# A change to a kernel

A Trainium2 kernel in raw Bass. Each change is traced through the code before it is run; then its result is given, and at the end why.

## The inputs

From the reference program:

~~~python
D_MODEL = 1024
BATCH = 1
SEQ = 256
DEPTH = 1
N_META = 16
S5_GROUP = 16
S5_GROUPS = 32
S5_WIDTH = S5_GROUP * S5_GROUPS
S5_STATE = 64
DT_MIN = 0.001
DT_MAX = 0.1
HG_HEADS = 4
HG_HEAD_DIM = 128
HG_WIDTH = HG_HEADS * HG_HEAD_DIM
CHUNK = 64
N_BRANCH = 2
IN_WIDTH = S5_WIDTH + 4 * HG_WIDTH + N_BRANCH * D_MODEL
IN_SPLITS = (S5_WIDTH, S5_WIDTH + HG_WIDTH, S5_WIDTH + 2 * HG_WIDTH,
             S5_WIDTH + 3 * HG_WIDTH, S5_WIDTH + 4 * HG_WIDTH)
N_EXPERTS = 32
TOP_K = 4
D_EXPERT = D_MODEL
SWIGLU_ALPHA = 1.702
SWIGLU_LIMIT = 7.0
MOE_BLOCK = 256
EPS = 1e-6
kernel_name = "hybrid_s5_hgrn2_moe_meta"
~~~

The reference program's inputs, by name, type and shape:

~~~text
x: float32 [1, 256, 1024]
meta_tokens: float32 [16, 1024]
norm1_gain: float32 [1, 1024]
w_in: float32 [1, 1024, 4608]
s5_lambda_re: float32 [1, 32, 64]
s5_lambda_im: float32 [1, 32, 64]
s5_log_dt: float32 [1, 32]
s5_b_re: float32 [1, 32, 64, 16]
s5_b_im: float32 [1, 32, 64, 16]
s5_c_re: float32 [1, 32, 16, 64]
s5_c_im: float32 [1, 32, 16, 64]
s5_d: float32 [1, 32, 16]
s5_w_glu: float32 [1, 512, 512]
hgrn_lb_logits: float32 [2, 512]
hgrn_norm_gain: float32 [1, 512]
w_branch_s5: float32 [1, 512, 1024]
w_branch_hgrn: float32 [1, 512, 1024]
w_out: float32 [1, 1024, 1024]
norm2_gain: float32 [1, 1024]
w_router: float32 [1, 1024, 32]
b_router: float32 [1, 32]
w_gate_up: float32 [1, 32, 1024, 2048]
b_gate_up: float32 [1, 32, 2048]
w_down: float32 [1, 32, 1024, 1024]
b_down: float32 [1, 32, 1024]
final_norm_gain: float32 [1024]
~~~

## The kernel

This version passes the check below. Parts that the changes do not touch are left out, as marked.

~~~python
from contextlib import ExitStack
import numpy as np
import concourse.bass as bass
from concourse import mybir
# ... lines 5 to 10 stand in the diff
P = 128
META, SEQ = 16, 256
TOK = META + SEQ
D = 1024
KD = D // P
# ... lines 16 to 20 left out
TT = SEQ // P
E = 32
TOPK = 4
SLOTS = 64
EXTRA = 20
ITEMS = E + EXTRA
# ... lines 27 to 30 left out
HEAD, ROUND = 2, 5
# ... lines 32 to 39 left out
C_ID, C_TRI, C_MASK = 0, P, 2 * P
C_T = C_MASK + len(LEVELS) * 64
C_IE = C_T + TOK
C_IS = C_IE + E
# ... lines 44 to 47 left out
C_ALL = C_SEL + META
def shape_constants():
# ... lines 50 to 53 left out
    for n, m in enumerate(LEVELS):
# ... lines 55 to 57 left out
        c[:, C_MASK + 64 * n:C_MASK + 64 * (n + 1)] = same & left
    c[:, C_T:C_T + TOK] = np.arange(TOK)
    c[:, C_IE:C_IE + E] = np.arange(E)
    c[:, C_IS:C_IS + SLOTS] = np.arange(SLOTS)
# ... lines 62 to 68 left out
def build(nc, a, out):
    with ExitStack() as ctx:
        def sb(name, shape, dt=F32):
            return ctx.enter_context(nc.sbuf_tensor(name, shape, dt))
        def sem(name):
            return ctx.enter_context(nc.semaphore(name))
        ringf = sb("ring", [P, RING * PC])
        cst = sb("cst", [P, C_ALL])
# ... lines 77 to 85 stand in the diff
        zero_c = sb("zero_c", [P, 4])
        rout = sb("rout", [P, 1400])
        ix = sb("ix", [P, TT, 8], U32)
        idx = sb("idx", [1, ITEMS + 5], I32)
        def at(t, lo, *dims):
            n = int(np.prod(dims))
            v = t[:, lo:lo + n]
            if len(dims) == 1:
                return v
            names = "abcd"[:len(dims)]
            return v.rearrange("p (%s) -> p %s" % (" ".join(names), " ".join(names)),
                               **{k: d for k, d in zip(names, dims)})
        gatesf, w_mix = mixed[:, 0:2 * KD * SEQ], mixed[:, 2 * KD * SEQ:14336]
        gates = gatesf.rearrange("p (a b) -> p a b", a=2 * KD)
        BEYOND = 6144
        def home(place, n=1):
            if HOME[place] < RING:
# ... lines 103 to 108 stand in the diff
        iota_e = cst[:, C_IE:C_IE + E]
        iota_s = cst[:, C_IS:C_IS + SLOTS]
        L0 = 6 * PC
        xnT = at(ringf, L0, KD, TOK)
# ... lines 113 to 115 left out
        v_a = at(ringf, L1, TT, W5)
        ogT = at(ringf, L1 + 1024, KW, SEQ)
        blk = at(ringf, L1 + 2048, 4, 4, P)
        win = [at(ringf, s * 4096, KD, 512) for s in range(2)]
        qT = at(ringf, 2 * PC, KW, SEQ)
# ... lines 121 to 133 left out
        xre = [at(ringf, H0 + i * SEQ, SEQ) for i in range(8)]
# ... lines 135 to 158 left out
        sg = at(ringf, M0 + 8720, KW, SEQ)
        osg = at(ringf, M0 + 9744, KW, SEQ)
# ... lines 161 to 166 left out
        yh = at(w_mix, 0, KW, SEQ)
        orn = at(w_mix, 1024, 1024)
        w_out = at(ringf, 0, KD, D)
        mrg = at(ringf, L0, KD, SEQ)
# ... lines 171 to 173 left out
        x2 = at(mixed, 0, TT, D)
        sumT = at(mixed, 2048, KD, SEQ)
        squares = at(mixed, 2048, D)
        gt = at(mixed, 2048, 512)
# ... lines 178 to 184 stand in the diff
        xgS = at(mixed, 5120, 512)
        brt = mixed[:, 5120:5120 + E]
        ysl = at(mixed, 5632, 512)
# ... lines 188 to 194 stand in the diff
        ps = [banks[i // 2][:, 512 * (i % 2):512 * (i % 2) + 512] for i in range(8)]
        lg, ex, mask = ([rout[:, 64 * j + 32 * t:64 * j + 32 * t + E] for t in range(TT)] for j in range(3))
        mx = [rout[:, 320 + 8 * t:328 + 8 * t] for t in range(TT)]
        nmx = [rout[:, 336 + t:337 + t] for t in range(TT)]
        den = [rout[:, 338 + t:339 + t] for t in range(TT)]
        ixf = [rout[:, 340 + 4 * t:344 + 4 * t] for t in range(TT)]
# ... lines 201 to 204 left out
        oh_all = rout[:, 480:480 + ITEMS + 2]
# ... lines 206 to 208 left out
        slT = rout[0:E, 640:640 + SEQ]
        wtT = rout[0:E, 896:896 + SEQ]
        islot = at(rout, 1152, TT, ITEMS + 2)
        iwt = at(rout, 1264, TT, ITEMS + 2)
        slot, wt = ([table[:, t, 0:E] for t in range(TT)] for table in (islot, iwt))
        s = {}
        for n in """consts xload0 xload1 meta rows ident_in gain1_in gain1_turned gain1_ready s5rows bload cload glu_w branch5_w branchh_w out_w expert_rows
                    router_w router_b lastgain win0 win0_rest win1 out_stored
                    ones_set u_moved xs_ready turned_x xnT_ready turned_m
                    rows_turned s5rows_turned s5cols_ready s5r_exp s5r_ang s5r_sin s5r_v
# ... lines 219 to 224 left out
                    x2_ready logit_mm logits_in exped mask_ready
                    rank_mm slot_ready tr_mm cnt_ready start_mm oh_ready item_mm idx_ready
                    rms_out pcol_in inv_m xm_ready ohb_used mixed sum_turned sumT_ready wrt_ready inv_ready count_ready og_used first_picks
# ... lines 228 to 234 stand in the diff
        win_d = a["w_in"].rearrange("l (k p) n -> p (l k) n", p=P)
        gu_d = a["w_gate_up"].rearrange("l e (i p u j) n -> p (l e i) u (j n)", i=UP // 2, p=P, u=2)
# ... lines 237 to 246 left out
        def load_piece(q, e, r, i=None):
            i, place = r % PIECES if i is None else i, r % PLACES
            if i < UP:
                q.dma_start(home(place).rearrange("p (a n) -> p a n", a=1), gu_d[:, bass.ds(e * (UP // 2) + i // 2, 1), i % 2, :])\
                    .then_inc(landed[place], 16)
            else:
                q.dma_start(home(place).rearrange("p (a n) -> p a n", a=1), dn_d[:, bass.ds(e, 1), i - UP, :])\
                    .then_inc(landed[place], 16)
        def load_pair(q, e, r):
            i, place = r % PIECES, r % PLACES
            src = gu2_d[:, bass.ds(e * (UP // 2) + i // 2, 1), :] if i < UP else dn2_d[:, bass.ds(e, 1), :]
# ... lines 258 to 260 left out
        BEFORE_LAST = HEAD + ROUND - 2
# ... lines 262 to 282 left out
        def _(sp):
            for t in range(TT):
                sp.dma_start(x[:, t, :], x_d[:, t, :]).then_inc(s["xload%d" % t], 16)
            for n in range(NG):
# ... lines 287 to 289 left out
                if n == 0:
                    sp.dma_start(win[0][:, :, 0:256], win_d[:, :, g * 512:g * 512 + 256]).then_inc(s["win0"], 16)
                    sp.dma_start(win[0][:, :, 256:512], win_d[:, :, g * 512 + 256:(g + 1) * 512]).then_inc(s["win0_rest"], 16)
                    sp.dma_start(cst[:, P:C_ALL], a["shape_consts"][:, P:C_ALL]).then_inc(s["consts"], 16)
                else:
                    sp.dma_start(win[n % 2], win_d[:, :, g * 512:(g + 1) * 512]).then_inc(s["win%d" % (n % 2)], 16)
                if n == 0:
                    sp.dma_start(bre, a["s5_b_re"].rearrange("l (i g) p h -> (g p) (l i) h", g=2)).then_inc(s["bload"], 16)
                    sp.dma_start(bim, a["s5_b_im"].rearrange("l (i g) p h -> (g p) (l i) h", g=2)).then_inc(s["bload"], 16)
                    sp.dma_start(cn[:, 0], a["s5_c_re"].rearrange("l (t g) h p -> (g h) (l t) p", t=4)).then_inc(s["cload"], 16)
# ... lines 300 to 305 stand in the diff
                    sp.dma_start(w_bh, a["w_branch_hgrn"].rearrange("l (k p) n -> p (l k) n", p=P)).then_inc(s["branchh_w"], 16)
            sp.wait_ge(s["proj"], len(PROJ))
# ... lines 308 to 315 left out
            for r in (3, 4):
                load_piece(sp, 0, r)
# ... lines 318 to 328 stand in the diff
                sp.dma_start(ysl[SLOTS * h:SLOTS * h + E, :],
                             a["b_down"].rearrange("l e n -> (l e) n")[:, 512 * h:512 * h + 512]).then_inc(s["down_bias"], 16)
# ... lines 331 to 338 left out
            def load_last_two(q):
                for n, (j, i) in enumerate(LAST_SLOTS):
                    r = BEFORE_LAST * PIECES + n
                    if i in (0, UP):
                        e = sp.value_load(idx[0:1, bass.ds(q * ROUND + BEFORE_LAST + j, 1)], min_val=0, max_val=E - 1)
                    sp.wait_ge(s["piece_used"], q * (ROUND * PIECES) + (r - PLACES + 1))
                    load_piece(sp, e, r, i)
            def load_more(q, lo, hi, last=False):
                e = None
                for r in range(lo, hi):
                    if e is None or r % PIECES == 0:
                        e = sp.value_load(idx[0:1, bass.ds(q * ROUND + r // PIECES, 1)], min_val=0, max_val=E - 1)
# ... lines 351 to 359 left out
            load_more(last_round, PLACES, BEFORE_LAST * PIECES, True)
            load_last_two(last_round)
            sp.wait_ge(s["piece_used"], rounds * (ROUND * PIECES) + (HEAD * PIECES - PLACES + 1))
            sp.dma_start(fgain, a["final_norm_gain"].rearrange("(o n) -> o n", o=1).to_broadcast([P, D])).then_inc(s["lastgain"], 16)
            for t in range(TT):
                for b in range(2):
                    hs = slice(512 * b, 512 * b + 512)
                    sp.wait_ge(s["w_last"], 2 * t + b + 1)
                    sp.dma_start(out.rearrange("b (t p) d -> p (b t) d", p=P)[:, t, hs], x2[:, t, hs]).then_inc(s["out_stored"], 16)
            sp.wait_ge(s["out_stored"], 16 * 2 * TT)
        @block.gpsimd
        def _(pool):
            nc.gpsimd.memset(ones[:, :], 1.0).then_inc(s["ones_set"], 1)
            pr = lambda n, k: a[n].rearrange("l (k p) -> (l k) p", p=P)
            pool.dma_start(xm[:, :], a["meta_tokens"]).then_inc(s["meta"], 16)
# ... lines 375 to 381 stand in the diff
                if m:
# ... lines 383 to 388 stand in the diff
            def link(ins):
                n_ach[0] += 1
                ins.then_inc(s["ach"], 1)
                act.wait_ge(s["ach"], n_ach[0])
            def f(o, i, fn, **k):
# ... lines 394 to 400 stand in the diff
                act.wait_ge(s["var_in"], n)
                f(v, v, ACT.Sqrt).then_inc(s["root_out"], 1)
# ... lines 403 to 405 left out
            act.wait_ge(s["var_in"], 1)
            mean_root(small[:, 4:5], P).then_inc(s["root_out"], 1)
            act.wait_ge(s["xload1"], 16)
            link(f(xsq[1], x[:, 1, :], ACT.Square, accum_out=small[:, 5:6]))
            mean_root(small[:, 5:6], P).then_inc(s["root_out"], 1)
            act.wait_ge(s["meta"], 16)
            link(f(xmn, xm[:, :], ACT.Square, accum_out=small[0:META, 8:9]))
            mean_root(small[0:META, 8:9], META).then_inc(s["root_out"], 1)
            act.wait_ge(s["s5rows"], 48)
            f(s5r[:, 2, :].rearrange("p (g n) -> p g n", g=2), small[0:ST, 0:2].unsqueeze(2).to_broadcast([ST, 2, 64]), ACT.Exp)\
# ... lines 416 to 418 left out
            for k in range(4, KD):
# ... lines 420 to 441 left out
            def proj_copy(dst, rows=P):
# ... lines 443 to 445 left out
                f(dst, ps[n % 2][0:rows, 0:dst.free_size()], ACT.Copy).then_inc(s["proj_free"], 1)
            dsts = [uT[:, m, :] for m in range(4)]
            dsts += [kT[:, m, :] for m in range(4)] + [qT[:, m, :] for m in range(4)]
            dsts += [v_a[:, 0, :], v_a[:, 1, :], v_parts] + [ogT[:, 0, :], (v_m[:, :], META)]
            dsts += [ogT[:, m, :] for m in range(1, 4)]
# ... lines 451 to 456 stand in the diff
            act.wait_ge(s["s5cols_ready"], 1)
# ... lines 458 to 463 left out
            for c in range(2):
                for g in range(2):
                    last = f(cz[:, c, :, g * 64:(g + 1) * 64], cn[:, c], ACT.Identity,
                             scale=cst[:, C_GC + 2 * c + g:C_GC + 2 * c + g + 1])
            last.then_inc(s["c_ready"], 1)
            next_proj()
            for i in range(ST):
# ... lines 471 to 488 left out
                if i == ST - 2:
                    act.wait_ge(s["acol"], 1)
# ... lines 491 to 539 left out
            def lay_sum(n, t, lo, hi, bank):
                act.wait_ge(s["sum_turned"], n)
                f(sumT[:, lo:hi, t * P:(t + 1) * P], ps[bank][:, 0:(hi - lo) * P].rearrange("p (a n) -> p a n", a=hi - lo), ACT.Copy)\
                    .then_inc(s["sumT_ready"], 1)
            def normed(t):
                act.wait_ge(s["inv_ready"], t + 1)
                f(x2[:, t, :], x[:, t, :], ACT.Identity, scale=small[:, 34 + t:35 + t]).then_inc(s["x2_ready"], 1)
# ... lines 547 to 555 left out
            act.wait_ge(s["logits_in"], TT)
            for t in range(TT):
                f(ex[t], lg[t], ACT.Exp, bias=nmx[t]).then_inc(s["exped"], 1)
            nc.scalar.preload_act_table(ACT.Sigmoid)
            def lay_gathered(w, bank):
# ... lines 561 to 570 stand in the diff
                lay_gathered(w + 1, 2)
                combine_parts(w + 1)
                act.wait_ge(s["piece_used"], (w + 1) * PIECES)
                f(ysl, ps[2][:, :], ACT.Copy).then_inc(s["ysl_ready"], 1)
# ... lines 575 to 578 left out
            last_item = act.value_load(idx[0:1, ITEMS + 1:ITEMS + 2], min_val=E - 1, max_val=ITEMS - 1)
            before_last = act.value_load(idx[0:1, ITEMS + 4:ITEMS + 5], min_val=E - 2, max_val=ITEMS - 2)
            with act.Fori(2, before_last) as w:
                one_item(w)
            act.wait_ge(s["gate_in"], last_item)
            f(sgm, gt, ACT.Sigmoid, scale=1.702).then_inc(s["gate_sg"], 1)
            lay_gathered(last_item, 2)
            act.wait_ge(s["gate_in"], n_items)
            f(sgm, gt, ACT.Sigmoid, scale=1.702).then_inc(s["gate_sg"], 1)
            nc.scalar.preload_act_table(ACT.Sqrt)
            combine_parts(last_item)
            act.wait_ge(s["piece_used"], last_item * PIECES + UP)
            f(ysl, ps[2][:, :], ACT.Copy).then_inc(s["ysl_ready"], 1)
            combine_parts(n_items)
            act.wait_ge(s["piece_used"], n_items * PIECES)
            f(ysl, ps[2][:, :], ACT.Copy).then_inc(s["ysl_ready"], 1)
            for t in range(TT):
                act.wait_ge(s[("comb0", "comb1")[t]], n_items + 1)
                link(f(squares, banks[3 - t][:, :], ACT.Square, accum_out=small[:, 40 + t:41 + t]))
                f(small[:, 40 + t:41 + t], small[:, 40 + t:41 + t], ACT.Sqrt, scale=1.0 / D, bias=zero_c[:, 2:3])\
                    .then_inc(s["root_out"], 1)
        @block.tensor
        def _(pe):
            def mm(o, l, r, start, stop):
                return nc.tensor.matmul(o, l, r, start=start, stop=stop, skip_group_check=True)
            def tr(o, i, n=P):
                return nc.tensor.transpose(o, i, ident[0:n, 0:n])
            def keep_warm(n, bank=2):
                for _ in range(n):
                    mm(ps[bank][:, 0:P], ones[:, :], ones[:, :], True, True)
            pe.wait_ge(s["ones_set"], 1)
# ... lines 610 to 616 stand in the diff
                    last = tr(ps[2 * t + k // 4][:, (k % 4) * P:(k % 4 + 1) * P], xs[t][:, k * P:(k + 1) * P])
                last.then_inc(s["turned_x"], 1)
                keep_warm(3 - t, 7)
            pe.wait_ge(s["xm_ready"], 1)
            for k in range(KD):
                last = tr(ps[5][:, k * META:(k + 1) * META], xmn[:, k * P:(k + 1) * P], META)
# ... lines 623 to 625 left out
            for j in range(3):
                last = tr(ps[4][:, j * ST:(j + 1) * ST], s5r[:, j, :], ST)
            last.then_inc(s["s5rows_turned"], 1)
            keep_warm(7, 7)
            n_proj = [0]
            def proj_tile(n, m):
                q = n_proj[0]
                n_proj[0] += 1
                if (n, m) == SUM_PARTS:
                    pe.wait_ge(s["proj_free"], PROJ.index((V_GROUP, 2)) + 1)
                    mm(ps[q % 2][0:META, :], cst[:, C_SEL:C_SEL + META], v_parts, True, True).then_inc(s["proj"], 1)
# ... lines 637 to 656 left out
            def bu(p):
# ... lines 658 to 660 left out
                for c in range(2):
                    for j in range(2):
                        i = 2 * p + j
                        r = 32 * ((i + 2 * c) % 4)
                        last = mm(ps[2 + 2 * j + c][:, 0:TOK], blk[r:r + 32, c, i // 4, :], (uT, uR)[c][r:r + 32, i // 4, :],
                                  True, True)
                last.then_inc(s["bu"], 1)
            def y_of(t):
# ... lines 669 to 671 left out
                for c in range(2):
                    for j in range(4):
                        r = 32 * j
                        o = ps[6 + t // 2][r:r + 32, (t % 2) * SEQ:(t % 2 + 1) * SEQ]
                        last = mm(o, blk[:, 2 + c, t, r:r + 32], (xre, xim)[c][(4 * t + j) % 8], c == 0, c == 1)
# ... lines 677 to 681 left out
            pe.wait_ge(s["xnT_ready"], 2)
            project()
# ... lines 684 to 692 stand in the diff
            pe.wait_ge(s["bz_ready"], 1)
            for c in range(2):
                for t in range(4):
                    last = tr(ps[2 + c][:, t * P:(t + 1) * P], bz[:, c, t, :])
# ... lines 697 to 702 left out
            for c in range(2):
                for t in range(4):
                    last = tr(ps[6 + c][:, t * P:(t + 1) * P], cz[:, c, t, :])
# ... lines 706 to 793 left out
            for b in range(2):
                mm(ps[6 + b][:, :], ones[:, :], o2[:, 512 * b:512 * b + 512], True, True).then_inc(s["ms_mm"], 1)
            for m in range(2, KD):
# ... lines 797 to 799 left out
            for m in range(KD):
                branch(1, m)
            def times_w_out(t, lo, hi, bank):
                for k in range(KD):
                    if t == 0 and lo == 0 and k % 2 == 0:
                        pe.wait_ge(s["mrg_ready"], k // 2 + 1)
                    last = mm(ps[bank][:, 0:hi - lo], mrg[:, k, t * P:(t + 1) * P], w_out[:, k, lo:hi], k == 0, k == KD - 1)
                last.then_inc(s["wo_mm"], 1)
            def turn_sum(n, t, lo, hi, bank):
                pe.wait_ge(s["mixed"], n)
                for k in range(lo, hi):
                    last = tr(ps[bank][:, (k - lo) * P:(k - lo + 1) * P], x[:, t, k * P:(k + 1) * P])
                last.then_inc(s["sum_turned"], 1)
            def logits(t, lo, hi, ready):
                pe.wait_ge(s["sumT_ready"], ready)
                for k in range(lo, hi):
                    last = mm(ps[(1, 5)[t]][:, 0:E], sumT[:, k, t * P:(t + 1) * P], wrt[:, k, :], k == 0, k == KD - 1)
# ... lines 817 to 824 stand in the diff
                    last = mm(ps[6][SLOTS * h:SLOTS * (h + 1), :], pick[:, t, :], x2[:, t, 512 * h:512 * h + 512],
                              t == 0, t == TT - 1)
                return last
# ... lines 828 to 843 left out
            mm(ps[1][:, 64:64 + E], tri, mask[0], True, True).then_inc(s["rank_mm"], 1)
            logits(1, 4, 6, 4)
            logits(1, 6, 8, 5).then_inc(s["logit_mm"], 1)
# ... lines 847 to 866 stand in the diff
                mm(ps[2][0:E, 0:1], tri[0:E, 0:E], cx, True, True)
                mm(ps[2][0:1, 1:2], ones[0:E, 0:1], cx, True, True).then_inc(s["start_mm"], 1)
            def slots_in_rows():
                pe.wait_ge(s["slot_ready"], 1)
                pe.wait_ge(s["count_ready"], 1)
                for t in range(TT):
                    tr(ps[2][0:E, t * P:(t + 1) * P], slot[t])
                    last = tr(ps[2][0:E, (2 + t) * P:(3 + t) * P], wt[t])
                last.then_inc(s["tr_mm"], 1)
            def further_items():
                pe.wait_ge(s["oh_ready"], 1)
                pe.wait_ge(s["ysl_ready"], 3)
                further = oh[:, E:ITEMS]
                for t in range(TT):
                    o = ps[2][:, P * t:P * (t + 1)]
                    mm(o[:, 0:EXTRA], slT[:, t * P:(t + 1) * P], further, True, False)
                    mm(o[:, 0:EXTRA], neg, ohc, False, True)
                    mm(o[:, 64:64 + EXTRA], wtT[:, t * P:(t + 1) * P], further, True, True)
# ... lines 885 to 890 stand in the diff
                                  t == 0, t == TT - 1)
                last.then_inc(s["gathered"], 1)
            def turn_gathered(w, bank):
                pe.wait_ge(s["xgs_ready"], w + 1)
# ... lines 895 to 904 stand in the diff
                pe.wait_ge(s["ysl_ready"], w + 1)
                for t, sm in ((0, "comb0"), (1, "comb1")):
                    for b in range(2):
                        hs = slice(SLOTS * b, SLOTS * (b + 1))
                        last = mm(ps[(6, 4)[t] + b][:, :], ctr[hs, t * P:(t + 1) * P], ysl[hs, :], first, True)
                    last.then_inc(s[sm], 1)
            turn_gathered(0, 7)
            def add_tokens(t, b):
                mm(ps[(6, 4)[t] + b][:, :], ident, x[:, t, 512 * b:512 * b + 512], False, True)
# ... lines 914 to 919 left out
            def gate_up(m, w, q=None, last=False):
# ... lines 921 to 926 stand in the diff
                    piece = landed_piece(m, i, q, last).rearrange("p (j b c h x) -> p j b h c x", j=2, b=2, h=2, x=8)
                    for j in range(2):
                        for b in range(2):
                            for h in range(2):
                                end = mm(ps[b][SLOTS * h:SLOTS * (h + 1), :], xgT[:, i % 2, j, i // 2, :], piece[:, j, b, h, :, :],
# ... lines 932 to 941 left out
            def turn_h(w):
                pe.wait_ge(s["h_done"], w + 1)
# ... lines 944 to 950 stand in the diff
                    for c in range(4):
                        for h in range(2):
# ... lines 953 to 986 stand in the diff
            n_rounds = pe.value_load(idx[0:1, ITEMS + 2:ITEMS + 3], min_val=(E - HEAD) // ROUND, max_val=(ITEMS - HEAD) // ROUND)
# ... lines 988 to 991 left out
            for m in range(HEAD, BEFORE_LAST):
# ... lines 993 to 996 left out
        def _(dve):
            n_dch = [0]
            V = nc.vector
            def link(ins):
                n_dch[0] += 1
                ins.then_inc(s["dch"], 1)
                dve.wait_ge(s["dch"], n_dch[0])
            def tt(o, i0, i1, op):
                return V.tensor_tensor(out=o, in0=i0, in1=i1, op=op)
            def ts(o, i, s1, s2, op0, op1=None):
                return V.tensor_scalar(o, i, s1, s2, op0, op1) if op1 is not None else V.tensor_scalar(o, i, s1, None, op0)
            def stt(o, i0, sc, i1, op0, op1):
                return V.scalar_tensor_tensor(out=o, in0=i0, scalar=sc, in1=i1, op0=op0, op1=op1)
            def wide(col, n):
                return col.unsqueeze(2).to_broadcast([col.shape[0], col.shape[1], n])
            MU, AD, SU = ALU.mult, ALU.add, ALU.subtract
# ... lines 1013 to 1016 left out
            def scaled(n, v, inv, dst, src):
                dve.wait_ge(s["root_out"], n)
# ... lines 1019 to 1025 left out
            V.tensor_tensor_reduce(xsq[0], x[:, 0, :], x[:, 0, :], 1.0, 0.0, MU, AD, small[:, 4:5]).then_inc(s["var_in"], 1)
            scaled(1, small[:, 4:5], small[:, 6:7], xs[0], x[:, 0, :]).then_inc(s["xs_ready"], 1)
            dve.wait_ge(s["gain1_turned"], 1)
# ... lines 1029 to 1053 left out
            ts(turn, turn, -0.5, None, ALU.max).then_inc(s["s5r_ang"], 1)
# ... lines 1055 to 1073 left out
            dve.wait_ge(s["rows_turned"], 1)
            V.tensor_copy(pcol[:, 8:40], ps[6][:, 8:40]).then_inc(s["pcol_in"], 1)
            dve.wait_ge(s["s5cols_ready"], 1)
            def mark(ins):
                n_dch[0] += 1
                ins.then_inc(s["dch"], 1)
                return n_dch[0]
            def after(n):
                dve.wait_ge(s["dch"], n)
# ... lines 1083 to 1105 left out
            tt(small[:, 16:20], pcol[:, 20:24], pcol[:, 16:20], SU).then_inc(s["acol"], 1)
# ... lines 1107 to 1253 left out
            def merge(br, b):
                dve.wait_ge(s["gate_sig"], 2 * br + 2)
                dve.wait_ge(s["br_mm"], 8 * br + 2 * b + 2)
                return tt((mrg[:, 2 * b:2 * b + 2, :], gates[:, KD + 2 * b:KD + 2 * b + 2, :])[br],
                          ps[4 * br + b][:, :].rearrange("p (a n) -> p a n", a=2),
                          gates[:, br * KD + 2 * b:br * KD + 2 * b + 2, :], MU)
# ... lines 1260 to 1269 left out
            for b in range(4):
                link(merge(1, b))
                tt(mrg[:, 2 * b:2 * b + 2, :], mrg[:, 2 * b:2 * b + 2, :], gates[:, KD + 2 * b:KD + 2 * b + 2, :], AD)\
                    .then_inc(s["mrg_ready"], 1)
            V.memset(ysl, 0.0).then_inc(s["ysl_ready"], 1)
            V.memset(pickw, 0.0)
            V.memset(neg, -float(SLOTS))
            V.memset(oh[:, ITEMS:ITEMS + 2], 0.0)
            V.memset(islot[:, :, ITEMS:ITEMS + 2], 0.0)
            V.memset(iwt[:, :, ITEMS:ITEMS + 2], 0.0)
            V.tensor_copy(oh[:, 0:E], ident[0:E, 0:E])
            for g in range(1, 4):
                V.tensor_copy(oh_up[g - 1][:, 0:E], ident[E * g:E * (g + 1), E * g:E * (g + 1)])
                last = V.memset(oh_up[g - 1][:, ITEMS:ITEMS + 2], 0.0)
# ... lines 1284 to 1290 stand in the diff
                tt(x[:, t, lo:hi], ps[bank][:, 0:hi - lo], x[:, t, lo:hi], AD).then_inc(s["mixed"], 1)
            def second_norm(t):
                link(V.tensor_tensor_reduce(x2[:, t, :], x[:, t, :], x[:, t, :], 1.0, 0.0, MU, AD, small[:, 32 + t:33 + t]))
                ts(small[:, 32 + t:33 + t], small[:, 32 + t:33 + t], 1.0 / D, EPS, MU, AD).then_inc(s["var_in"], 1)
            def inverse(t):
                dve.wait_ge(s["root_out"], 4 + t)
                V.reciprocal(small[:, 34 + t:35 + t], small[:, 32 + t:33 + t]).then_inc(s["inv_ready"], 1)
            def chosen(t):
# ... lines 1299 to 1304 left out
                link(tt(hit, iota_e.unsqueeze(1).to_broadcast([P, TOPK, E]), ix[:, t, 0:TOPK].unsqueeze(2).to_broadcast([P, TOPK, E]), ALU.is_equal))
                V.tensor_reduce(mask[t], hit.rearrange("p k e -> p e k"), AX, AD).then_inc(s["mask_ready"], 1)
                ts(nmx[t], mx[t][:, 0:1], -1.0, None, MU).then_inc(s["logits_in"], 1)
            def slots_of(t):
                link(stt(slot[t], mask[t], 4096.0, ps[(1, 5)[t]][:, 64:64 + E], MU, AD))
            def first_pick(t):
                return ts(pick[:, t, :], iota_s, 4096.0, slot[t][:, 0:1], AD, ALU.is_equal)
            def pick_part(t, w):
                return ts(pick[:, t, :], iota_s, islot[:, t, bass.ds(w, 1)], None, ALU.is_equal)
# ... lines 1314 to 1321 left out
            dve.wait_ge(s["mixed"], 2)
# ... lines 1323 to 1328 left out
            dve.wait_ge(s["mixed"], 5)
# ... lines 1330 to 1339 left out
            first_pick(1).then_inc(s["pick_ready"], 1)
            dve.wait_ge(s["first_picks"], 1)
            ts(slot[0], slot[0], -4096.0, None, AD)
            dve.wait_ge(s["pick_ready"], 1)
            link(ts(slot[1], slot[1], -4096.0, None, AD))
            both = range(TT)
            dve.wait_ge(s["rank_mm"], 3)
            link(V.tensor_copy(cnt, ps[3][0:E, 0:1]))
            link(ts(cx, cnt, float(SLOTS), None, ALU.is_gt))
            for j in (2, 3):
                ins = stt(cx, cnt, float(SLOTS * j), cx, ALU.is_gt, AD)
# ... lines 1351 to 1353 left out
            dve.wait_ge(s["exped"], TT)
# ... lines 1355 to 1357 left out
            for t in both:
                last = ts(wt[t], ex[t], den[t], None, MU)
            last.then_inc(s["slot_ready"], 1)
            def take_gathered(w, bank):
                dve.wait_ge(s["xg_turned"], w + 1)
                tt(xgT.rearrange("p b j h n -> p (b j h) n"), ps[bank][:, :].rearrange("p (a n) -> p a n", a=KD),
                   wide(gain_x, SLOTS), MU).then_inc(s["xg_ready"], 1)
            take_gathered(0, 7)
            dve.wait_ge(s["slot_ready"], 1)
# ... lines 1367 to 1372 stand in the diff
                dve.wait_ge(s["piece_used"], w * PIECES + (UP if more else UP - DOWN))
                pair = [ps[b][:, :].rearrange("p (f g) -> p g f", g=2) for b in range(2)]
                for b in range(2):
                    last = ts(gt[:, 256 * b:256 * (b + 1)], pair[b][:, 0, :], LIMIT, None, ALU.min)
                last.then_inc(s["gate_in"], 1)
                for b in range(2):
                    last = ts(up[:, 256 * b:256 * (b + 1)], pair[b][:, 1, :], LIMIT, -LIMIT, ALU.min, ALU.max)
                last.then_inc(s["w_gate"], 1)
                dve.wait_ge(s["w_gate"], w + 1)
                stt(up, up, 1.0, gt, AD, MU).then_inc(s["w_up"], 1)
# ... lines 1383 to 1396 stand in the diff
                    dve.wait_ge(s["ohb_used"], w + 1)
                    expert_of(w + 1).then_inc(s["ohb_ready"], 1)
# ... lines 1399 to 1401 left out
            link(ts(half[:, 0:1], ps[2][0:1, 1:2], 1.0 / ROUND, 0.4, MU, AD))
            link(ts(half[:, 0:1], half[:, 0:1], MAGIC, None, AD))
            link(ts(half[:, 0:1], half[:, 0:1], MAGIC, None, SU))
            ts(idx[0:1, ITEMS + 2:ITEMS + 3], half[:, 0:1], float((E - HEAD) // ROUND), None, AD)
            ts(idx[0:1, ITEMS + 3:ITEMS + 4], half[:, 0:1], float((E - HEAD) // ROUND - 1), None, AD)
            ts(idx[0:1, ITEMS + 1:ITEMS + 2], half[:, 0:1], float(ROUND), float(E - 1), MU, AD)
            ts(idx[0:1, ITEMS + 4:ITEMS + 5], half[:, 0:1], float(ROUND), float(E - 2), MU, AD)
            ts(idx[0:1, ITEMS:ITEMS + 1], half[:, 0:1], float(ROUND), float(E), MU, AD).then_inc(s["count_ready"], 1)
            js, ja, jb = (j3[:, EXTRA * k:EXTRA * (k + 1)] for k in range(3))
            link(ts(js, iota_e[0:E, 0:EXTRA], first, None, SU))
            ts(ja, js, 0.0, None, ALU.is_ge)
            link(ts(jb, js, cx, None, ALU.is_lt))
# ... lines 1414 to 1416 left out
            link(ts(js, js, 1.0, None, AD))
            tt(ohc, js, oh[:, E:ITEMS], MU)
            dve.wait_ge(s["tr_mm"], 1)
            V.tensor_copy(slT, ps[2][0:E, 0:SEQ])
            V.tensor_copy(wtT, ps[2][0:E, SEQ:2 * SEQ]).then_inc(s["oh_ready"], 1)
# ... lines 1422 to 1430 left out
            last_item = dve.value_load(idx[0:1, ITEMS + 1:ITEMS + 2], min_val=E - 1, max_val=ITEMS - 1)
# ... lines 1432 to 1435 left out
            for t in range(TT):
                dve.wait_ge(s["root_out"], 6 + t)
# ... lines 1438 to 1459 left out
~~~

## The check

Each version is built for the chip and then run in the instruction-level simulator with its race detector on. The run must end, and the outputs must be finite and agree with the reference within bounds. A version can fail by a data race, a semaphore race, a deadlock, NaN or inf, wrong values, a read of memory that it has not written, or a refusal by the build. The simulator fills memory that was never written with NaN and refuses most reads of bytes that still belong to an earlier tile. The race detector takes semaphore waits and drains, with what follows from them, as order. Queue order serves between TensorE's matmuls and transposes, except in the row-tile case below; on another engine it does not order a compute instruction's write after an earlier compute instruction's read, whatever the distance. It also counts as data races, when nothing orders them, two engines on one PSUM bank and 32-partition quadrant, reads included; two matmuls from different row tiles of one tiling mode into one bank and quadrant; and two Pool instructions in which different Q7 cores both read or both write the same 16 partitions, the cores being counted from each operand's start partition. A wait on an engine's compute instruction covers its earlier compute instructions. Most reads of SBUF or PSUM bytes last written under another tensor's name are refused, padding included.

## Change 1, to the kernel above

~~~diff
--- before.py
+++ after.py
@@ -5,6 +5,7 @@
 F32 = mybir.dt.float32
 I32 = mybir.dt.int32
 U32 = mybir.dt.uint32
+BF16 = mybir.dt.bfloat16
 ALU = mybir.AluOpType
 ACT = mybir.ActivationFunctionType
 AX = mybir.AxisListType.X
@@ -77,9 +78,7 @@
         x = sb("x", [P, TT, D])
         mixed = sb("mixed", [P, 14336])
         ones = sb("ones", [P, P])
-        prow = sb("prow", [24, P])
-        grow1 = sb("grow1", [8, P])
-        grow = sb("grow", [2, 4 * P])
+        early = sb("early", [P, 1024])
         pcol = sb("pcol", [P, 40])
         s5c = sb("s5c", [P, 4, ST])
         small = sb("small", [P, 64])
@@ -103,6 +102,12 @@
                 return ringf[:, HOME[place] * PC:(HOME[place] + n) * PC]
             lo = BEYOND + (HOME[place] - RING) * PC
             return mixed[:, lo:lo + n * PC]
+        prow = early[0:24, 0:P]
+        grow1 = early[0:8, P:2 * P]
+        grow = early[0:2, 2 * P:6 * P]
+        SPLIT = 3 * E
+        bias_parts = early[0:SPLIT, :].bitcast(BF16)
+        bias_in = mixed[0:SPLIT, 2048:4096]
         ident = cst[:, C_ID:C_ID + P]
         tri = cst[:, C_TRI:C_TRI + P]
         steps = cst[:, C_T:C_T + TOK]
@@ -178,7 +183,6 @@
         sgm = at(mixed, 2560, 512)
         up = at(mixed, 3072, 512)
         hT = at(mixed, 3584, 4, 2, SLOTS)
-        bgu = at(mixed, 4096, 512)
         xgT = at(mixed, 4608, 2, 2, 2, SLOTS)
         wrt = at(mixed, 4608, KD, E)
         lgq = at(mixed, 4864, TT, P)
@@ -188,7 +192,7 @@
         ctr = at(cst, C_MASK, SEQ)
         pick = at(cst, C_MASK + 256, TT, SLOTS)
         pickw = at(cst, C_MASK + 384, TT, 2, SLOTS)
-        ohb = cst[:, C_MASK + 640:C_MASK + 640 + SLOTS]
+        ohb = cst[0:SPLIT, C_MASK + 640:C_MASK + 640 + SLOTS // 2].bitcast(BF16)
         fgain = ringf[:, HOME[2] * PC:HOME[2] * PC + D]
         gain1, gain2, gain_x = pcol[:, 0:8], pcol[:, 8:16], pcol[:, 32:40]
         banks = [ctx.enter_context(nc.psum_tensor(f"ps{2 * i}", [P, 1024], F32)) for i in range(4)]
@@ -228,7 +232,7 @@
                     pick_ready gathered xg_ready gate_in gate_sg h_done
                     ct_mm ct_ready ysl_ready comb0 comb1 piece_used w_last xgs_ready xg_turned
                     grow_in down_bias
-                    acol dch ach w_gate w_up ohb_ready h_turned hT_ready w_pickw var_in root_out""".split():
+                    acol dch ach w_gate w_up ohb_ready h_turned hT_ready w_pickw var_in root_out bias_rounded bias_left bias_ready""".split():
             s[n] = sem(n)
         landed = [sem(f"landed{i}") for i in range(PLACES)]
         x_d = a["x"].rearrange("b (t p) d -> p (b t) d", p=P)
@@ -300,6 +304,8 @@
                     sp.dma_start(cn[:, 1], a["s5_c_im"].rearrange("l (t g) h p -> (g h) (l t) p", t=4)).then_inc(s["cload"], 16)
                 if n == 2:
                     sp.dma_start(w_glu, a["s5_w_glu"].rearrange("l (k p) n -> p (l k) n", p=P)).then_inc(s["glu_w"], 16)
+                    for g in range(3):
+                        sp.dma_start(bias_in[E * g:E * (g + 1), :], a["b_gate_up"].rearrange("l e n -> (l e) n")).then_inc(s["expert_rows"], 16)
                 if n == 4:
                     sp.dma_start(w_b5, a["w_branch_s5"].rearrange("l (k p) n -> p (l k) n", p=P)).then_inc(s["branch5_w"], 16)
                 if n == 5:
@@ -318,11 +324,6 @@
             sp.wait_ge(s["br_mm"], 16)
             sp.dma_start(wrt, a["w_router"].rearrange("l (k p) n -> p (l k) n", p=P)).then_inc(s["router_w"], 16)
             sp.dma_start(brt, a["b_router"].to_broadcast([P, E])).then_inc(s["router_b"], 16)
-            for g in range(4):
-                b, h = g // 2, g % 2
-                sp.dma_start(bgu[E * g:E * (g + 1), :].rearrange("p (c x) -> p c x", x=8),
-                             a["b_gate_up"].rearrange("l e (c h x) -> (l e) c h x", h=2, x=8)[:, 64 * b:64 * b + 64, h, :])\
-                    .then_inc(s["expert_rows"], 16)
             load_piece(sp, 0, 5)
             sp.wait_ge(s["ysl_ready"], 1)
             for h in range(2):
@@ -375,7 +376,7 @@
             pool.dma_start(prow[0:8, :], pr("norm2_gain", 8)).then_inc(s["rows"], 16)
             pool.dma_start(prow[8:16, :], pr("hgrn_lb_logits", 8)).then_inc(s["rows"], 16)
             pool.dma_start(prow[16:20, :], pr("hgrn_norm_gain", 4)).then_inc(s["rows"], 16)
-            pool.dma_start(grow[:, :], a["norm2_gain"].rearrange("l (i c) -> (l i) c", c=4 * P)).then_inc(s["grow_in"], 16)
+            pool.dma_start(grow, a["norm2_gain"].rearrange("l (i c) -> (l i) c", c=4 * P)).then_inc(s["grow_in"], 16)
             pool.dma_start(prow[20:24, :], a["s5_d"].rearrange("l (k g) h -> (l k) (g h)", k=4)).then_inc(s["rows"], 16)
             for m in range(KW):
                 pool.wait_ge(s["proj_free"], m + 1)
@@ -383,6 +384,20 @@
                     pool.wait_ge(s["u_moved"], 32 * m)
                 for h in range(2):
                     pool.dma_start(uR[64 * h:64 * (h + 1), m, :], uT[64 * (1 - h):64 * (2 - h), m, :]).then_inc(s["u_moved"], 16)
+            pool.wait_ge(s["expert_rows"], 48)
+            pool.wait_ge(s["rows_turned"], 1)
+            pool.wait_ge(s["gain1_turned"], 1)
+            nc.gpsimd.tensor_copy(bias_parts, bias_in).then_inc(s["bias_rounded"], 1)
+            pool.wait_ge(s["bias_rounded"], 1)
+            nc.gpsimd.tensor_tensor(out=bias_in, in0=bias_in, in1=bias_parts, op=ALU.subtract).then_inc(s["bias_left"], 1)
+            pool.wait_ge(s["bias_left"], 1)
+            nc.gpsimd.tensor_copy(bias_parts[E:2 * E, :], bias_in[E:2 * E, :])
+            nc.gpsimd.tensor_copy(bias_parts[2 * E:3 * E, :], bias_in[2 * E:3 * E, :]).then_inc(s["bias_rounded"], 1)
+            pool.wait_ge(s["bias_rounded"], 2)
+            nc.gpsimd.tensor_tensor(out=bias_in[2 * E:3 * E, :], in0=bias_in[2 * E:3 * E, :], in1=bias_parts[2 * E:3 * E, :], op=ALU.subtract)\
+                .then_inc(s["bias_left"], 1)
+            pool.wait_ge(s["bias_left"], 2)
+            nc.gpsimd.tensor_copy(bias_parts[2 * E:3 * E, :], bias_in[2 * E:3 * E, :]).then_inc(s["bias_ready"], 1)
         @block.scalar
         def _(act):
             n_ach = [0]
@@ -394,7 +409,7 @@
                 return nc.scalar.activation(o, i, fn, **k)
             act.dma_start(small[0:ST, 0:2], a["s5_log_dt"].rearrange("l (i g) -> (l i) g", g=2)).then_inc(s["s5rows"], 16)
             act.dma_start(cst[:, 0:P], a["shape_consts"][:, 0:P]).then_inc(s["ident_in"], 16)
-            act.dma_start(grow1[:, :], a["norm1_gain"].rearrange("l (k p) -> (l k) p", p=P)).then_inc(s["gain1_in"], 16)
+            act.dma_start(grow1, a["norm1_gain"].rearrange("l (k p) -> (l k) p", p=P)).then_inc(s["gain1_in"], 16)
             act.dma_start(s5r[:, 0, :], a["s5_lambda_re"].rearrange("l (i g) p -> (l i) (g p)", g=2)).then_inc(s["s5rows"], 16)
             act.dma_start(s5r[:, 1, :], a["s5_lambda_im"].rearrange("l (i g) p -> (l i) (g p)", g=2)).then_inc(s["s5rows"], 16)
             def root(n, v):
@@ -451,6 +466,8 @@
             dsts += [gates[:, m, :] for m in range(16)]
             def next_proj(n=1):
                 for _ in range(n):
+                    if len(dsts) == KD:
+                        act.wait_ge(s["bias_ready"], 1)
                     d = dsts.pop(0)
                     proj_copy(*d) if isinstance(d, tuple) else proj_copy(d)
             next_proj()
@@ -561,10 +578,10 @@
                 act.wait_ge(s["gathered"], w + 1)
                 f(xgS, ps[bank][:, :], ACT.Copy).then_inc(s["xgs_ready"], 1)
             lay_gathered(0, 6)
-            def combine_parts(w):
+            def combine_parts(w, bank=0):
                 act.wait_ge(s["ct_mm"], w + 1)
-                f(ctr, ps[3][:, 0:SEQ], ACT.Copy).then_inc(s["ct_ready"], 1)
-            combine_parts(0)
+                f(ctr, ps[bank][:, 0:SEQ], ACT.Copy).then_inc(s["ct_ready"], 1)
+            combine_parts(0, 3)
             def one_item(w):
                 act.wait_ge(s["gate_in"], w + 1)
                 f(sgm, gt, ACT.Sigmoid, scale=1.702).then_inc(s["gate_sg"], 1)
@@ -610,7 +627,7 @@
             keep_warm(14, 7)
             pe.wait_ge(s["ident_in"], 16)
             pe.wait_ge(s["gain1_in"], 16)
-            tr(ps[6][:, 0:8], grow1[:, :], 8).then_inc(s["gain1_turned"], 1)
+            tr(ps[6][:, 0:8], grow1, 8).then_inc(s["gain1_turned"], 1)
             for t in range(TT):
                 pe.wait_ge(s["xs_ready"], t + 1)
                 for k in range(KD):
@@ -684,9 +701,9 @@
             pe.wait_ge(s["rows"], 64)
             pe.wait_ge(s["grow_in"], 16)
             pe.wait_ge(s["gain1_ready"], 1)
-            tr(ps[6][:, 8:32], prow[:, :], 24)
+            tr(ps[6][:, 8:32], prow, 24)
             for j in range(4):
-                last = tr(ps[6][:, 32 + 2 * j:34 + 2 * j], grow[:, :].rearrange("p (c j) -> p j c", j=4)[:, j, :], 2)
+                last = tr(ps[6][:, 32 + 2 * j:34 + 2 * j], grow.rearrange("p (c j) -> p j c", j=4)[:, j, :], 2)
             last.then_inc(s["rows_turned"], 1)
             project()
             pe.wait_ge(s["consts"], 16)
@@ -817,8 +834,8 @@
                 return last
             def add_bias(b):
                 for h in range(2):
-                    rows = slice(E * (2 * b + h), E * (2 * b + h + 1))
-                    last = mm(ps[b][SLOTS * h:SLOTS * (h + 1), :], ohb[rows, :], bgu[rows, :], True, False)
+                    last = mm(ps[b][SLOTS * h:SLOTS * (h + 1), :], ohb,
+                              bias_parts.rearrange("p (b c h x) -> p b h c x", b=2, h=2, x=8)[:, b, h, :, :], True, False)
                 return last
             def gather_part(t):
                 for h in range(2):
@@ -847,20 +864,20 @@
             pe.wait_ge(s["first_picks"], 1)
             pe.wait_ge(s["x2_ready"], 1)
             gather_part(0)
-            keep_warm(4)
+            pe.wait_ge(s["bias_ready"], 1)
+            pe.wait_ge(s["ohb_ready"], 1)
+            add_bias(0)
+            add_bias(1).then_inc(s["ohb_used"], 1)
+            keep_warm(2)
             pe.wait_ge(s["mask_ready"], 2)
             mm(ps[5][:, 64:64 + E], tri, mask[1], True, False)
             mm(ps[5][:, 64:64 + E], ones[:, :], mask[0], False, True).then_inc(s["rank_mm"], 1)
+            pe.wait_ge(s["pick_ready"], 1)
+            pe.wait_ge(s["x2_ready"], 2)
+            gather_part(1).then_inc(s["gathered"], 1)
             for t in range(TT):
                 last = mm(ps[3][0:E, 0:1], mask[t], ones[:, 0:1], t == 0, t == TT - 1)
             last.then_inc(s["rank_mm"], 1)
-            pe.wait_ge(s["expert_rows"], 64)
-            pe.wait_ge(s["ohb_ready"], 1)
-            add_bias(0)
-            pe.wait_ge(s["pick_ready"], 1)
-            pe.wait_ge(s["x2_ready"], 2)
-            gather_part(1).then_inc(s["gathered"], 1)
-            add_bias(1).then_inc(s["ohb_used"], 1)
             def first_of_further():
                 pe.wait_ge(s["cnt_ready"], 1)
                 pe.wait_ge(s["ysl_ready"], 2)
@@ -885,6 +902,7 @@
                 mm(ps[2][0:1, 2 * P:2 * P + EXTRA], cst[0:E, C_PI:C_PI + 1], further, True, True).then_inc(s["item_mm"], 1)
             def gather(w, bank):
                 pe.wait_ge(s["pick_ready"], w + 1)
+                pe.wait_ge(s["ysl_ready"], w)
                 for t in range(TT):
                     for h in range(2):
                         last = mm(ps[bank][SLOTS * h:SLOTS * (h + 1), :], pick[:, t, :], x2[:, t, 512 * h:512 * h + 512],
@@ -895,10 +913,10 @@
                 for j in range(4):
                     last = tr(ps[bank][:, j * P:(j + 1) * P], xgS.rearrange("p (c j) -> p j c", j=4)[:, j, :])
                 last.then_inc(s["xg_turned"], 1)
-            def turn_last(w1):
+            def turn_last(w1, bank=0):
                 pe.wait_ge(s["w_pickw"], w1)
                 for t in range(TT):
-                    last = tr(ps[3][:, t * P:(t + 1) * P], pickw[:, t, :, :].rearrange("p a b -> p (a b)"))
+                    last = tr(ps[bank][:, t * P:(t + 1) * P], pickw[:, t, :, :].rearrange("p a b -> p (a b)"))
                 last.then_inc(s["ct_mm"], 1)
             def add_last(w, first=False):
                 pe.wait_ge(s["ct_ready"], w + 1)
@@ -921,6 +939,7 @@
                 pe.wait_ge(s["xg_ready"], w + 1)
                 if m > 0:
                     pe.wait_ge(s["ohb_ready"], w + 1)
+                    pe.wait_ge(s["ct_ready"], w + 1)
                     add_bias(0)
                     add_bias(1).then_inc(s["ohb_used"], 1)
                 for i in range(UP):
@@ -944,7 +963,7 @@
                 for c in range(4):
                     end = tr(ps[3][:, c * P:(c + 1) * P], up.rearrange("p (c q) -> p q c", q=4)[:, c, :])
                 end.then_inc(s["h_turned"], 1)
-            def down(m, w, next_turn, q=None, last=False):
+            def down(m, w, q=None, last=False):
                 pe.wait_ge(s["hT_ready"], w + 1)
                 for i in range(DOWN):
                     piece = landed_piece(m, UP + i, q, last)
@@ -953,34 +972,34 @@
                             end = mm(ps[2][SLOTS * h:SLOTS * (h + 1), :], hT[:, c, i, :],
                                      piece[:, c * D + 512 * h:c * D + 512 * h + 512], i == 0 and c == 0, i == DOWN - 1 and c == 3)
                     end.then_inc(s["piece_used"], 1)
-                    if i == 0:
-                        turn_last(next_turn)
             def item(m, q=None, last=False):
                 w = m if q is None else pe.snap(q * ROUND + m)
                 on = (lambda v: v) if q is None else pe.snap
                 gate_up(m, w, q, last)
+                gather(on(w + 1), 2)
                 if m == 0:
-                    turn_last(1)
+                    turn_last(1, 3)
                     pe.wait_ge(s["down_bias"], 32)
                 add_last(w, m == 0)
-                gather(on(w + 1), 2)
                 turn_h(w)
                 turn_gathered(on(w + 1), 1)
-                down(m, w, on(w + 2), q, last)
+                turn_last(on(w + 2))
+                down(m, w, q, last)
             def last_two(q):
                 w0 = pe.snap(q * ROUND + BEFORE_LAST)
                 w1 = pe.snap(q * ROUND + BEFORE_LAST + 1)
                 gate_up(BEFORE_LAST, w0, q, True)
+                gather(w1, 2)
                 add_last(w0)
-                gather(w1, 2)
                 turn_h(w0)
                 turn_gathered(w1, 1)
+                turn_last(pe.snap(w0 + 2))
                 gate_up(BEFORE_LAST + 1, w1, q, True)
-                down(BEFORE_LAST, w0, pe.snap(w0 + 2), q, True)
-                pe.wait_ge(s["ct_ready"], w1 + 1)
+                down(BEFORE_LAST, w0, q, True)
                 turn_h(w1)
                 add_last(w1)
-                down(BEFORE_LAST + 1, w1, pe.snap(w1 + 2), q, True)
+                turn_last(pe.snap(w1 + 2))
+                down(BEFORE_LAST + 1, w1, q, True)
             for m in range(HEAD + ROUND):
                 item(m)
             pe.wait_ge(s["count_ready"], 1)
@@ -1284,7 +1303,7 @@
             link(last)
             V.tensor_copy(idx[0:1, 0:E], iota_e[0:1, :])
             def expert_of(w):
-                return V.tensor_copy(ohb, oh_all[:, bass.ds(w, 1)].to_broadcast([P, SLOTS]))
+                return V.tensor_copy(ohb, oh_all[0:SPLIT, bass.ds(w, 1)].to_broadcast([SPLIT, SLOTS]))
             expert_of(0).then_inc(s["ohb_ready"], 1)
             def add_mixers(n, t, lo, hi, bank):
                 dve.wait_ge(s["wo_mm"], n)
@@ -1367,6 +1386,13 @@
             for t in range(TT):
                 last = V.tensor_copy(pickw[:, t, :, 0:E], wt[t].unsqueeze(1).to_broadcast([P, 2, E]))
             last.then_inc(s["w_pickw"], 1)
+            def weights_of(w):
+                dve.wait_ge(s["ct_mm"], w + 1)
+                for t in range(TT):
+                    for h in range(2):
+                        last = ts(pickw[:, t, h, :], iota_s, islot[:, t, bass.ds(w, 1)], iwt[:, t, bass.ds(w, 1)],
+                                  ALU.is_equal, MU)
+                last.then_inc(s["w_pickw"], 1)
             def one_item(w, more=True):
                 if more:
                     picks(w + 1).then_inc(s["pick_ready"], 1)
@@ -1383,14 +1409,9 @@
                 dve.wait_ge(s["w_up"], w + 1)
                 dve.wait_ge(s["gate_sg"], w + 1)
                 tt(up, up, sgm, MU).then_inc(s["h_done"], 1)
+                weights_of(w)
                 dve.wait_ge(s["h_turned"], w + 1)
                 V.tensor_copy(hT, ps[3][:, :].rearrange("p (a b c) -> p a b c", a=4, b=2)).then_inc(s["hT_ready"], 1)
-                dve.wait_ge(s["ct_mm"], w + 1)
-                for t in range(TT):
-                    for h in range(2):
-                        last = ts(pickw[:, t, h, :], iota_s, islot[:, t, bass.ds(w, 1)], iwt[:, t, bass.ds(w, 1)],
-                                  ALU.is_equal, MU)
-                last.then_inc(s["w_pickw"], 1)
                 if more:
                     take_gathered(w + 1, 1)
                 if more:
~~~

### Trace

1. The diff, hunk by hunk:
   - BF16 is added.
   - `prow`, `grow1` and `grow` become views of one tensor, `early` [128,1024]. `bias_parts` is `early[0:96]` as bf16 [96,2048]. `bias_in` is `mixed[0:96, 2048:4096]`.
   - `bgu` goes. `ohb` becomes [96,64] bf16 in `cst`.
   - Semaphores `bias_rounded`, `bias_left` and `bias_ready` are added.
   - SP loads `bias_in` three times at n == 2, and the four `bgu` loads go.
   - Pool splits the bias into three bf16 parts.
   - ACT waits on `bias_ready` in `next_proj`. `combine_parts` reads bank 0, or bank 3 for item 0.
   - PE: `add_bias` has K = 96. The first `add_bias` calls and `gather_part(1)` move. `gather` waits on `ysl_ready`. `turn_last` writes bank 0. `gate_up` waits on `ct_ready`. `item` and `last_two` are reordered.
   - DVE: `weights_of` moves ahead of the `h_turned` wait.

2. Does Pool overwrite `early` while it is still read? `grow1` is read by the transpose behind `gain1_turned`. `prow` and `grow` are read by those behind `rows_turned`. Pool waits on both, and the loads were awaited by PE before them. All bytes carry the name `early`. Closed.

3. Are the Pool steps ordered between Q7 cores? The 96-row copy starts at partition 0, so core 2 writes 32-47. The later copy starts at 32, where core 0 writes 32-47. `bias_left` >= 1 stands between them. The two neighbouring copies write 32-63 and 64-95, which are disjoint. The subtract waits `bias_rounded` 2 and the last copy waits `bias_left` 2. The Trainium skill's GPSIMD page asks for exactly such a semaphore wait where a Pool instruction reads partitions that a different core wrote in the preceding one. Values: part 0 = bf16(b), part 1 = bf16(b - part 0), part 2 = the rounded remainder. Closed.

4. Do the gates overwrite `bias_in`? `gates[:, m, :]` occupies columns 256m onward, so `bias_in` lies under m = 8 to 15. `len(dsts) == KD` (8) is true just before gates[8] is popped, and `bias_ready` is awaited there. Pool depends only on early events. Any earlier users of these columns are on lines left out.

5. `add_bias` operands: both start at partition 0, K = 96, both bf16. Column b*1024 + c*16 + h*8 + x equals the old (64b+c)*16 + 8h + x. `oh_all[0:96]` holds three copies of the one-hot, so the parts sum. Closed.

6. The first `add_bias(1)` now comes before the `pick_ready` wait and writes bank 1, where DVE reads the rank of t = 0 (`ps[1][:, 64:96]`). Is that read finished? PE has awaited `first_picks` 1 before `gather_part(0)`. That pick uses `slot[0]`, made by the linked `slots_of(0)`. The exact increment is on a line left out, but `gather_part(0)` rests on it too. For bank 0, `logits(1, 6, 8, 5)` already awaited `sumT_ready` 5. Nothing printed reads bank 0 late.

7. Item 0 on PE: `gate_up`, `gather(1,2)` with `ysl_ready` >= 1, then `turn_last(1, 3)` giving ct_mm = 1. ACT reads bank 3 and gives ct_ready = 1. `add_last(0)` awaits that before `turn_h(0)` writes bank 3. `turn_h(0)` waits h_done 1, so DVE has read banks 0 and 1. `turn_last(2)` needs `w_pickw` 2, from `weights_of(0)`, which needs only ct_mm 1. Then ct_mm = 2. No cycle here.

8. A middle item, w = 10: `gate_up` waits `ct_ready` 11. ACT's `one_item(9)` runs `combine_parts(10)` after ct_mm 11, which PE made at the end of item 9 by `turn_last(11)`. ACT's wait before it is for `gate_in` 10, met by item 9's gate_up. So ct_ready = 11 comes. `gather(11, 2)` waits `ysl_ready` 11, i.e. ACT has copied item 9's bank 2. `turn_last(12)` writes bank 0 after h_done 11, and the next gate_up waits for ACT's read of it. Closed.

9. The last two, with n_items = 32 as the example (half = 0). The index values are: `ITEMS + 1` gives last_item = 31 and `ITEMS + 4` gives before_last = 30. So w0 = 30 and w1 = 31. ACT's `Fori(2, before_last)` ends with `one_item(29)`, whose `combine_parts(30)` leaves ct_ready = 31. PE's `gate_up(BEFORE_LAST, 30)` waits ct_ready 31 and passes. Then come `gather(31, 2)`, `add_last(30)`, `turn_h(30)`, `turn_gathered(31, 1)` and `turn_last(32)`, giving ct_mm = 32.

10. Does `gate_up(BEFORE_LAST + 1, 31)` pass its new wait? m > 0, so it executes `pe.wait_ge(s["ct_ready"], w + 1)`, which is ct_ready >= 32. Only `combine_parts(31)` gives 32. ACT's printed tail, untouched by the diff, is in order: `act.wait_ge(s["gate_in"], last_item)` (31), sigmoid, `lay_gathered(last_item, 2)`, `act.wait_ge(s["gate_in"], n_items)` (32), sigmoid, `preload_act_table`, and only then `combine_parts(last_item)`.

11. Can `gate_in` reach 32 without that gate_up? DVE increments it in `one_item(31, more=False)` after `piece_used >= w * PIECES + (UP - DOWN)`. That is 30*PIECES + UP + UP, with PIECES = UP + DOWN. Before the second gate_up, PE has used only 30*PIECES + UP. The missing UP increments lie inside the second gate_up, after its wait. So PE waits for ACT's ct_ready 32, ACT for DVE's gate_in 32, and DVE for PE's piece_used. The cycle is closed.

12. Could another count or a larger n_items avoid it? Each further round shifts all three numbers by 5 alike. In the version before, PE's ct_ready wait stood after the second gate_up and `down(BEFORE_LAST)`, so ACT's order suited it. The change puts the wait ahead of it.

13. Weighing: the bias split, the gates overlay and the move to bank 0 are ordered by printed waits in the ordinary items. The second gate_up of `last_two` enters a three-engine cycle on every schedule and for every item count. The forecast is a hang near the end of the kernel, with PE at `ct_ready`, ACT at `gate_in` and DVE at `piece_used`.

Verdict before the run: it deadlocks (chance of passing: 3 in 100).

### Result

The version deadlocked.

~~~text
DeadlockException: Deadlock detected!
simulate(): machine quiescent with 47 timeline(s) still parked — deadlock:
  core 0 I-1237: parked on SemWait { wait: SyncWait { sync_type: semaphore, id: 217, ant_name: Some("gate_in"), wait_mode: sem_ge_reg, wait_value: None, wait_reg: Some("Activation_tmp_load_idx_1182") }, receive_overhead_ns: 8 }
  core 0 I-3542: parked on SemWait { wait: SyncWait { sync_type: semaphore, id: 221, ant_name: Some("ct_ready"), wait_mode: sem_ge_reg, wait_value: None, wait_reg: Some("PE_tmp_3512") }, receive_overhead_ns: 29 }
[cut]
~~~

## Trying a fix

Steps 10 and 11 found it: I-1237 is ACT at `gate_in` for `n_items`, I-3542 PE at `ct_ready` for `w1 + 1`; the cut list hides DVE. A repair can run `combine_parts(last_item)` before that ACT wait; dropping PE's wait alone would expose bank 0.

~~~diff
--- before.py
+++ after.py
@@ -601,8 +601,8 @@
             f(sgm, gt, ACT.Sigmoid, scale=1.702).then_inc(s["gate_sg"], 1)
             lay_gathered(last_item, 2)
+            combine_parts(last_item)
             act.wait_ge(s["gate_in"], n_items)
             f(sgm, gt, ACT.Sigmoid, scale=1.702).then_inc(s["gate_sg"], 1)
             nc.scalar.preload_act_table(ACT.Sqrt)
-            combine_parts(last_item)
             act.wait_ge(s["piece_used"], last_item * PIECES + UP)
             f(ysl, ps[2][:, :], ACT.Copy).then_inc(s["ysl_ready"], 1)
~~~

For 32 items, `turn_last(32)` needs only `weights_of(30)`, which follows `gate_sg` 31, so `ct_mm` reaches 32 without the second gate_up. ACT then gives `ct_ready` 32, PE runs on, and `gate_in` 32 follows. `ctr` is rewritten only after `add_last(30)`, which precedes `turn_last(32)` on PE. All counts stay the same. The remaining risk is a race hidden by the hang, perhaps in bank 2 around left-out lines. Chance of passing: 82 in 100.

The patched version passed the check.

The run confirms that the new ACT order clears the hang and that no race hidden by it shows in this check; the patched version was not run on a chip. The patch cures the fault and keeps all of the change, but the last sigmoid now queues behind `combine_parts(last_item)`. "needs only `weights_of(30)`" is too narrow: `turn_last(32)` also follows `turn_gathered(w1, 1)`, whose `xgs_ready` 32 comes from `lay_gathered(last_item, 2)`. The messages name the semaphores but give no wait values; that the two waits are for `n_items` and `w1 + 1` follows from the recount.

## Why change 1 failed

The deciding rule comes from the code: semaphore waits that need each other cannot be met. A chip should hang too: the Trainium skill's page on debugging hangs names an unsatisfiable set of semaphore waits among the usual causes of a kernel hang; that was not run.

The trace in hindsight. The forecast was right. Steps 10 and 11 decided it: `ct_ready` 32, `gate_in` 32 and 30 * PIECES + 2 * UP all recount. Step 12 is false in "shifts all three numbers by 5 alike": a round adds 5 to `ct_ready` and `gate_in`, but 5 * PIECES to the `piece_used` threshold; the cycle remains. Step 8 is inexact, with its conclusion intact: `turn_last(11)` stands before item 9's `down`, not at the end of the item, and ACT's last wait before `combine_parts(10)` is for `gathered` 11 in `lay_gathered(10, 2)`, which item 9's `gather(10, 2)` meets. Step 4 left any earlier users of the columns to omitted lines. Step 6 rested on the omitted `first_picks` increment, and step 11 on the omitted `more=False` call, which the `UP - DOWN` arithmetic supports. The definition of `PIECES` and ACT's load of `n_items`, on which steps 10 and 11 and the fix rest, are on left-out lines too. The patched version keeps the bias split, the gate overlay and the bank 0 moves, which settles those doubts for the check only.

To carry over. When a wait is added or moved, work out for each place that runs it, every call of a helper and the peeled last items included, which increment meets it, and whether the producing engine first waits, directly or through another engine, for work behind that wait.
